# A change to a kernel

A Trainium2 kernel in raw Bass. Each change is traced through the code before it is run; then its result is given, and at the end why.

## The inputs

From the reference program:

~~~python
D_MODEL = 1024
BATCH = 1
SEQ = 256
DEPTH = 2
SC_WIDTH = D_MODEL // 2
SC_KERNEL = 3
MLA_HEADS = 8
MLA_NOPE = 64
MLA_ROPE = 32
MLA_V = 64
MLA_Q_RANK = 384
MLA_KV_RANK = 256
ROPE_BASE = 10000.0
Q_BLOCK = 128
IN_COLS = 3 * SC_WIDTH + MLA_Q_RANK + MLA_KV_RANK + MLA_ROPE
MIX_WIDTH = SC_WIDTH + MLA_HEADS * MLA_V
CONF_KERNEL = 31
CONF_WIDTH = D_MODEL
D_FF = 4 * D_MODEL
N_EVEN = (DEPTH + 1) // 2
N_ODD = DEPTH // 2
EPS = 1e-6
DEPTH_2 = 1
HEAD_DIM = 64
ROPE_THETA = 10000.0
NORM_EPS = 1e-6
NEG_INF = -1e30
DIFF_HEADS = 4
DIFF_V_DIM = 2 * HEAD_DIM
DIFF_WIDTH = DIFF_HEADS * DIFF_V_DIM
NSA_HEADS = 8
NSA_KV_GROUPS = 2
NSA_HEADS_PER_GROUP = NSA_HEADS // NSA_KV_GROUPS
NSA_WIDTH = NSA_HEADS * HEAD_DIM
KV_COLS = NSA_KV_GROUPS * HEAD_DIM
CMP_BLOCK = 32
CMP_STRIDE = 16
CMP_HIDDEN = 4 * HEAD_DIM
SLC_BLOCK = 64
SLC_TOPK = 16
WINDOW = 512
NSA_Q_BLOCK = 64
N_BRANCHES = 3
MIX_WIDTH_2 = DIFF_WIDTH + NSA_WIDTH
_drawn_inputs = setup_inputs
def setup_inputs(seed=0):
    out = dict(first_inputs(seed))
    for name, value in second_inputs(seed + 1).items():
        if name != "x":
            out[name + "_2"] = value
    return out
def setup_inputs(seed=0):
    import zlib
    import numpy as np
    out = dict(_drawn_inputs(seed))
    spreads = {}
    factors = {'even_q_norm': 8.0,
     'even_kv_norm': 7.534,
     'odd_b_pw1': 3.904,
     'odd_ln_b': 4.138,
     'lambda_q1_2': 200.0,
     'lambda_q2_2': 8.0,
     'lambda_k2_2': 8.0,
     'diff_subln_2': 3.244,
     'k_cmp_pos_2': 64.0,
     'v_cmp_pos_2': 4.585,
     'ffn_post_norm_2': 3.014,
     'lambda_k1_2': 8.0,
     'k_cmp_w1_2': 5.223,
     'k_cmp_w2_2': 5.025}
    for name, (base, spread) in spreads.items():
        noise = np.random.default_rng([zlib.crc32(name.encode()), seed]).standard_normal(out[name].shape)
        drawn = base * np.exp(spread * noise) if base else spread * noise
        out[name] = jnp.asarray(drawn.astype(out[name].dtype))
    for name, factor in factors.items():
        out[name] = (out[name] * factor).astype(out[name].dtype)
    return out
~~~

## The kernel

This version passes the check below. Parts that the changes do not touch are left out, as marked.

~~~python
from contextlib import ExitStack
import numpy as np
import concourse.bass as bass
from concourse import mybir
F32 = mybir.dt.float32
F32R = mybir.dt.float32r
BF16 = mybir.dt.bfloat16
I32 = mybir.dt.int32
ALU = mybir.AluOpType
ACT = mybir.ActivationFunctionType
AX = mybir.AxisListType.X
ds = bass.ds
P = 128
T = 256
M = T // P
# ... lines 16 to 27 left out
FFT = 128
BLOCKS = 3
# ... lines 30 to 32 left out
HD = 64
# ... lines 34 to 52 left out
def shape_constants():
# ... lines 54 to 57 left out
    inv = (1.0 / (np.float32(10000.0) ** (np.arange(0, HD, 2, dtype=np.float32) / np.float32(HD)))).astype(np.float32)
# ... lines 59 to 74 left out
    half = np.arange(1, FFT // 2)
    k = np.concatenate([half, half, [FFT // 2, 0]])
    is_sin = np.arange(FFT) // (FFT // 2 - 1) == 1
    is_sin[FFT - 2:] = False
    weight = np.where(np.arange(FFT) < FFT - 2, 2.0, 1.0) / FFT
    def wave(sin, at):
        angle = 2 * np.pi * ((np.outer(at, k)) % FFT) / FFT
        return np.where(sin[None, :], np.sin(angle), np.cos(angle))
    row = np.arange(P)
    tokens = (row, P + row, np.where(row < 64, P + row, row))
    both = np.arange(FFT) < FFT - 2
    for i, (first, end) in enumerate(SPANS):
        at = tokens[i] - (first - CONV_PAD)
        inside = (at >= 0) & (at < FFT)
        c[:, C_FWD + i * P:C_FWD + (i + 1) * P] = np.where(inside[:, None], wave(is_sin, at), 0.0)
        at = tokens[i] - first
        inside = (tokens[i] >= first) & (tokens[i] < end)
        g1 = wave(is_sin, at) * weight
        g2 = wave(~is_sin, at) * weight * np.where(is_sin, 1.0, -1.0) * both
# ... lines 94 to 99 stand in the diff
    c[0:TAPS, C_TAPS:C_TAPS + P] = 0.5 * wave(np.zeros(FFT, bool), t)
    c[0:TAPS, C_TAPS + P:C_TAPS + 2 * P] = 0.5 * wave(np.ones(FFT, bool), t) * both
    return c
STAGES = [("w_in_gate", 2), ("w_in_tall", 3), ("w_in_conv", 4), ("w_uq", 2), ("w_ukv", 1), ("w_out", 4),
          ("mlp0", 4 * MLP_BLOCKS), ("pw1", 8), ("pw2", 4), ("mlp1", 4 * MLP_BLOCKS),
          ("w_in_2", 12), ("cmp", 4), ("w_out_2", 4), ("ffn", 3 * FF_BLOCKS)]
FIRST = {}
_n = 0
for _name, _count in STAGES:
    FIRST[_name] = _n
# ... lines 110 to 112 left out
assert FIRST["ffn"] % RING == 0
# ... lines 114 to 126 left out
def two_blocks(nc, a, out):
    with ExitStack() as ctx:
# ... lines 129 to 131 left out
        def S(name):
            if name not in sems:
                sems[name] = ctx.enter_context(nc.semaphore(name))
            return sems[name]
# ... lines 136 to 140 left out
        hl2 = sb("hl2", [P, 5, 2 * T], F32R)
# ... lines 142 to 144 left out
        col = sb("col", [P, 1, P])
# ... lines 146 to 150 left out
        def AR(at, *dims, p=P, p0=0):
            n = int(np.prod(dims))
            v = arena[p0:p0 + p, at:at + n]
            if len(dims) == 2:
                return v.rearrange("p (a b) -> p a b", a=dims[0])
            if len(dims) == 3:
                return v.rearrange("p (a b c) -> p a b c", a=dims[0], b=dims[1])
            if len(dims) == 4:
                return v.rearrange("p (a b c d) -> p a b c d", a=dims[0], b=dims[1], c=dims[2])
            return v
# ... lines 161 to 176 left out
        zz = [AR(1536 * i, 2, BLOCKS, T) for i in range(2)]
        fwd_t, inv_t = AR(3072, BLOCKS, P), AR(3456, 2 * BLOCKS, P)
# ... lines 179 to 191 stand in the diff
        tok2 = AR(0, 2048)
        nqt = [v.rearrange("p (a b d) -> p a b d", a=4, b=3) for v in (
# ... lines 194 to 205 left out
        kcv = hl2[:, :, :].rearrange("p a b -> p (a b)")[:, 0:1088].rearrange("p (a i w) -> p a i w", a=2, i=2)
# ... lines 207 to 263 left out
        def vcol(name, i, n=1):
            return col[:, 0, VC[name] + i:VC[name] + i + n]
# ... lines 266 to 274 stand in the diff
            v = ps[:, bank:bank + 4, :].rearrange("p b (h t) -> p (b h) t", h=2)
            return v[:, k0:k0 + n, :]
# ... lines 277 to 295 left out
        pos_cols = col[:, 0, VC["kpos"]:VC["kpos"] + 32].rearrange("p (a j) -> p a j", a=2)
# ... lines 297 to 301 left out
        pw1 = a["odd_w_pw1"][0].rearrange("(k p) (h n) -> p k h n", p=P, h=2)
# ... lines 303 to 327 left out
        for c, (n0, n) in enumerate(W2C):
# ... lines 329 to 334 left out
        def slot_of(n):
            return n % RING if n < FIRST["ffn"] else (n - FIRST["ffn"]) % FF_RING
        def back(n):
            return RING if n < FIRST["ffn"] + FF_RING else FF_RING
        def width_of(n):
            return piece[n][0] * piece[n][1] if n in piece else PIECE
        def parts_of(n):
            if n in piece:
                return len(piece[n][2])
            if n < FIRST["ffn"]:
                return 1
            q = n - FIRST["ffn"]
            return 2 if q < 2 or (q < 2 + 3 * (FF_BLOCKS - 1) and (q - 2) % 3 < 2) else 1
        def landed_at(n):
            return 16 * sum(parts_of(q) for q in range(n + 1) if slot_of(q) == slot_of(n))
# ... lines 350 to 355 stand in the diff
                def load(n):
                    k, w, srcs = piece[n]
                    if n >= back(n):
                        sp.wait_ge(S("w_split"), n - back(n) + 1)
                    dst = pv(raw, n)
                    for i, src in enumerate(srcs):
                        part = w // len(srcs)
                        sp.dma_start(dst[:, :, i * part:(i + 1) * part], src).then_inc(S(f"landed{slot_of(n)}"), 16)
                def load_gain(s, src):
                    if s >= 4:
                        sp.wait_ge(S("gain_used"), max(s, 6) - 3)
                    sp.dma_start(gain[s % 4][:, :], src.partition_broadcast(P)).then_inc(S(f"gain{s % 4}"), 16)
# ... lines 368 to 370 left out
                def load_x(m):
                    sp.dma_start(x[:, m, :], a["x"][0, m * P:(m + 1) * P, :]).then_inc(S(f"x_in{m}"), 16)
                def load_half(n, j):
                    sp.dma_start(pv(raw, n)[:, 2 * j:2 * j + 2, :], piece[n][2][0][:, 2 * j:2 * j + 2, :])\
# ... lines 375 to 382 left out
                def small(dst, src, sem="small"):
                    sp.dma_start(dst, src).then_inc(S(sem), 16)
# ... lines 385 to 392 left out
                sp.dma_start(posi[:, :], a["positions"][0].rearrange("(m p) -> p m", p=P),
                              allow_slow_non_contiguous=True).then_inc(S("small"), 16)
                sp.dma_start(subln, a["diff_subln_2"][0].rearrange("(p o) -> p o", o=1),
                              allow_slow_non_contiguous=True).then_inc(S("small"), 16)
                at = 0
                for src in (a["even_q_norm"][0], a["even_kv_norm"][0], a["lambda_q1_2"][0],
                            a["lambda_k1_2"][0], a["lambda_q2_2"][0], a["lambda_k2_2"][0]):
                    n = src.shape[0]
                    small(bc[:, at:at + n], src.partition_broadcast(P))
                    at += n
                for u in range(2):
                    small(w2k[:, :, u, :], view_k(a["k_cmp_w2_2"][0]))
                small(w2v[:, :, :], view_k(a["v_cmp_w2_2"][0]))
# ... lines 406 to 411 left out
                def load_in_loop(n, i, per, src, cols=None):
                    slot = n % RING if per == 4 else (n - FIRST["ffn"]) % FF_RING
                    sp.wait_ge(S("w_split"), i * per + (n - (RING if per == 4 else FF_RING) + 1))
                    dst = raw[slot][:, :].rearrange("p (k n) -> p k n", k=src.shape[1])
                    if cols is not None:
                        dst = dst[:, :, cols[0]:cols[1]]
                    sp.dma_start(dst, src).then_inc(S(f"landed{slot}"), 16)
                def load_conv():
                    consts = a["shape_constants"]
                    small(arena[:, 3072:4224], consts[:, C_FWD:C_SEL], "dft_in")
                    small(sel_raw.rearrange("p i t -> p (i t)"), consts[:, C_SEL:C_TAPS], "dft_in")
# ... lines 423 to 436 stand in the diff
                            load_in_loop(n + h, turn, 4, mlp1[layer][:, 4 * h:4 * h + 4, ds(i * 512, 512)])
                    def down(n, i, turn):
# ... lines 439 to 441 left out
                    with sp.Fori(1, MLP_BLOCKS) as i:
                        up(n0 + 2 - 4, i, i)
                        down(n0 + 4 - 4, i - 1, i)
                    if layer == 0:
                        load_gain(4, gains[4])
# ... lines 447 to 455 stand in the diff
                load_mlp(1, FIRST["mlp1"])
                load_gain(9, gains[9])
                load_gain(10, gains[10])
                for n in range(FIRST["w_in_2"], FIRST["ffn"]):
                    load(n)
                f0 = FIRST["ffn"]
                def gate_up(n, i, turn):
                    for h in range(2):
                        for g, w in enumerate((w_gate, w_up)):
                            load_in_loop(n + h, turn, 3, w[:, 4 * h:4 * h + 4, ds(i * 256, 256)], (256 * g, 256 * g + 256))
                gate_up(f0, 0, 0)
                with sp.Fori(1, FF_BLOCKS) as i:
                    gate_up(f0 - 1, i, i)
                    load_in_loop(f0 + 1, i, 3, w_down[:, ds((i - 1) * 2, 2), :])
                sp.wait_ge(S("pe_piece"), f0)
                load_gain(11, gains[11])
                n = N_PIECES - 1
                sp.wait_ge(S("w_split"), n - FF_RING + 1)
                sp.dma_start(raw[slot_of(n)][:, :].rearrange("p (k n) -> p k n", k=2),
                             w_down[:, 2 * FF_BLOCKS - 2:2 * FF_BLOCKS, :]).then_inc(S(f"landed{slot_of(n)}"), 16)
                for m in range(M):
                    for h in range(2):
                        sp.wait_ge(S("x_new"), 4 * 5 + 2 * m + h + 1)
                        sp.dma_start(out[0, m * P:(m + 1) * P, 512 * h:512 * h + 512], x[:, m, 512 * h:512 * h + 512])\
                            .then_inc(S("stored"), 16)
                sp.wait_ge(S("stored"), 16 * 2 * M)
            @block.gpsimd
            def _(gp):
                me = Steps(gp, S("pool_step"))
                cursor = [0]
                def hi(n):
                    gp.wait_ge(S(f"landed{slot_of(n)}"), landed_at(n))
                    if n >= back(n):
                        gp.wait_ge(S("pe_piece"), n - back(n) + 1)
                    w = width_of(n)
                    gp.tensor_scalar(w_hi[slot_of(n)][:, 0:w], raw[slot_of(n)][:, 0:w], 1.0, 0.0,
                                     ALU.mult, ALU.add).then_inc(S("w_hi"), 1)
# ... lines 493 to 515 left out
                def row_rsqrt(dst, sums, m, eps=EPS):
                    squares[0] += 2
                    gp.wait_ge(S("ssq"), squares[0])
                    h = sums[:, 2 * m:2 * m + 1]
                    me.link(gp.tensor_scalar(h, h, sums[:, 2 * m + 1:2 * m + 2], eps, ALU.add, ALU.add))
                    gp.tensor_tensor(dst[:, m:m + 1], h, mhalf[:, 0:1], ALU.pow).then_inc(S("rstd"), 1)
                def one_over_square(m):
                    squares[0] += 2
                    gp.wait_ge(S("ssq"), squares[0])
# ... lines 525 to 578 left out
                means = ssx.rearrange("p (m h) -> p m h", m=M)[:, :, 0].unsqueeze(1).to_broadcast([P, 2, M])
# ... lines 580 to 588 left out
                for i, (gate, row) in enumerate(((gate_b, first_row), (gate_c, first_row_2))):
                    gp.wait_ge(S("wide_read"), 2 * i + 2)
                    factor = row.rearrange("p m t -> p (m t)").unsqueeze(1).to_broadcast([P, 4, T])
                    gp.tensor_tensor(gate, gate, factor, ALU.mult).then_inc(S("gate_scaled"), 1)
                gains_product(0, 1)
# ... lines 594 to 600 stand in the diff
                    gp.wait_ge(S("w_hi"), cursor[0])
                    hi_until(n0 + 7)
# ... lines 603 to 670 left out
            def _(dve):
                me = Steps(dve, S("dve_step"))
                link = me.link
                tt, stt, tsc = dve.tensor_tensor, dve.scalar_tensor_tensor, dve.tensor_scalar
# ... lines 675 to 696 left out
                def piece_done(n, turn=0, per=0):
                    dve.wait_ge(S("pe_piece"), turn * per + n + 1)
                def act_lo(src, k0, n, count, scale=1.0):
                    dve.wait_ge(S("act_hi"), count)
                    dst, high = act_hl[:, k0:k0 + n, T:2 * T], act_hl[:, k0:k0 + n, 0:T].bitcast(F32)
                    if scale == 1.0:
                        tt(dst, src, high, ALU.subtract).then_inc(S("act_lo"), 1)
                    else:
                        stt(dst, src, scale, high, ALU.mult, ALU.subtract).then_inc(S("act_lo"), 1)
# ... lines 706 to 713 left out
                def post_gain(m, h=None):
                    if m == 0:
# ... lines 716 to 720 left out
                        dve.wait_ge(S("ssq"), ssqs[0] + 1)
                        link(gain_half(0, 0))
                    else:
                        dve.wait_ge(S("ssq"), ssqs[0] + h + 1)
# ... lines 725 to 773 left out
                def low_tile(m, bank):
                    for k0 in range(0, KD, TILE_STEP[m]):
                        low_half(m, bank, k0)
                def boundary_later(s, last):
# ... lines 778 to 783 left out
                    dve.wait_ge(S("ssq"), base + 3)
# ... lines 785 to 787 left out
                    dve.wait_ge(S("ssq"), base + 4)
# ... lines 789 to 818 left out
                def boundary(s, last):
# ... lines 820 to 825 left out
                    low_tile(0, TURN_BANK[s])
                    post_gain(1, 1)
# ... lines 828 to 834 stand in the diff
                def rope(dst, src, cos, sin, ta, tb, half):
                    idx = (slice(None),) * (len(dst.shape) - 1)
                    first, second = idx + (slice(0, half),), idx + (slice(half, 2 * half),)
                    link(tt(ta, src, cos, ALU.mult))
                    link(tt(tb[first], src[second], sin[first], ALU.mult))
                    link(tt(tb[second], src[first], sin[second], ALU.mult))
                    return tt(dst, ta, tb, ALU.add)
                def first_lo_half(n, j):
                    dve.wait_ge(S("w_hi" if j else "front_hi"), n + 1)
                    c = slice(1024 * j, 1024 * j + 1024)
                    ins = tt(w_lo[n][:, c], raw[n][:, c], w_hi[n][:, c].bitcast(F32), ALU.subtract)
# ... lines 846 to 871 left out
                dve.tensor_copy(col[:, 0, 0:VROWS], ps[:, ACC + 3, 0:VROWS]).then_inc(S("cols_read"), 1)
# ... lines 873 to 881 left out
                dve.wait_ge(S("small"), 16 * 12)
# ... lines 883 to 980 left out
                tt(gate_b, gate_b, gate_c, ALU.mult).then_inc(S("ya"), 1)
# ... lines 982 to 1045 left out
                def gated(b):
                    for m in range(M):
                        dve.wait_ge(S("gate_tanh"), 2 * b + m + 1)
                        stt(nrm[:, m, T * b:T * b + T], eg[:, m, :], 1.0, ps[:, PW_BANKS[b][m], 0:T], ALU.add, ALU.mult)\
                            .then_inc(S("u"), 1)
                def filtered(b):
                    for i, blks in enumerate((slice(0, 2), slice(2, 3))):
                        dve.wait_ge(S("fwd"), 2 * b + i + 1)
                        if i == 0:
                            dve.wait_ge(S("pq_out"), 2)
                            if b >= 2:
# ... lines 1057 to 1082 stand in the diff
                for m in range(M):
                    row_stats(m, 1)
# ... lines 1085 to 1219 left out
                def compressed_shift():
# ... lines 1221 to 1229 left out
                    tt(pcv, pcv, cmx.unsqueeze(2).to_broadcast([P, 16, 15]), ALU.subtract).then_inc(S("cshift"), 1)
# ... lines 1231 to 1289 left out
                def silu_gate(i, first=False):
                    for j in range(2):
                        dve.wait_ge(S("ff_half"), 2 * i + j + 1)
                        dst = (gsum, usum)[j]
# ... lines 1294 to 1302 left out
                    tt(hb[:, 0:2, :], gsum, usum, ALU.mult).then_inc(S("ff_hidden"), 1)
# ... lines 1304 to 1330 left out
            def _(act):
# ... lines 1332 to 1334 left out
                def small(dst, src, sem="small"):
                    act.dma_start(dst, src).then_inc(S(sem), 16)
# ... lines 1337 to 1340 left out
                def piece_done(n, turn=0, per=0):
                    act.wait_ge(S("pe_piece"), turn * per + n + 1)
                def act_high(src, k0, n, scale=1.0):
                    f(act_hl[:, k0:k0 + n, 0:T], src, ACT.Copy, scale=scale).then_inc(S("act_hi"), 1)
                turns, outs = [0], [0]
                def hi(n):
                    act.wait_ge(S(f"landed{slot_of(n)}"), landed_at(n))
                    if n >= back(n):
                        act.wait_ge(S("pe_piece"), n - back(n) + 1)
                    act.wait_ge(S("w_hi"), n)
                    w = width_of(n)
                    f(w_hi[slot_of(n)][:, 0:w], raw[slot_of(n)][:, 0:w], ACT.Copy).then_inc(S("w_hi"), 1)
                squares = [0]
                def square(m, src, total, at=0):
                    squares[0] += 1
                    f(junk[:, m, at:at + src.shape[1]], src, ACT.Square, scale=1.0 / D ** 0.5, accum_out=total)\
                        .then_inc(S("ssq"), 1)
# ... lines 1358 to 1370 left out
                def high_tile(m, bank):
                    n = TILE_STEP[m]
                    for k0 in range(0, KD, n):
                        turns[0] += 1
                        act.wait_ge(S("turned"), turns[0])
                        f(act_hl[:, k0:k0 + n, m * P:(m + 1) * P], turned_part(bank, m, k0, n), ACT.Copy)\
                            .then_inc(S("act_hi"), 1)
# ... lines 1378 to 1381 left out
                def boundary_later(s, last):
# ... lines 1383 to 1385 left out
                    hi(last + 2)
                    high_tile(0, TURN_BANK[s])
                    post_square(1, 1, last)
                    if s == 4:
                        hi(last + 4)
                        x_squares(s, 0)
                        high_tile(1, TURN_BANK[s])
# ... lines 1393 to 1395 left out
                    high_tile(1, TURN_BANK[s])
                    hi(last + 3)
                    if s < 5:
                        hi(last + 4)
                    x_squares(s, 1)
                    act.wait_ge(S("ssq"), squares[0])
                def boundary(s, last):
                    post_square(0, 0, last)
                    post_square(0, 1, last)
                    x_squares(s, 0)
                    post_square(1, 0, last)
# ... lines 1407 to 1415 stand in the diff
                        act.wait_ge(S("turned"), turns[0])
                        act_high(turned(bank, 2 * j, 2), 2 * j, 2)
# ... lines 1418 to 1423 left out
                def first_high(i):
                    m, k0, n = FIRST_STEPS[i]
                    act.wait_ge(S("turned"), FIRST_TURNS.index(i) + 1)
                    for k in range(k0, k0 + n):
                        ins = f(act_hl[:, k, m * P:(m + 1) * P], first_turned(m, k), ACT.Copy, scale=gain_col[:, k:k + 1])
                    ins.then_inc(S("act_hi"), 1)
                def second_piece_half(j):
# ... lines 1431 to 1433 left out
                    f(w_hi[1][:, c], raw[1][:, c], ACT.Copy).then_inc(S("w_hi" if j else "front_hi"), 1)
# ... lines 1435 to 1477 left out
                for i, (k, n) in enumerate(((0, 2), (2, 2), (4, 1))):
                    act.wait_ge(S("lat_turned"), i + 1)
                    f(hl2[:, k:k + n, 0:T], turned(ACC, k, n), ACT.Copy).then_inc(S("lat_hi"), 1)
# ... lines 1481 to 1485 left out
                for m in range(M):
                    src = tall_out(ACC, m, NH * QKD).rearrange("p (h d) -> p h d", h=NH)[:, :, 0:NOPE]
                    f(qf[:, m, :, 0:NOPE], src, ACT.Copy).then_inc(S("q_nope"), 1)
# ... lines 1489 to 1492 left out
                f(kf[:, 0, :, 0:NOPE], kv_0[:, :, 0:NOPE], ACT.Copy).then_inc(S("kv_0"), 1)
                def queries_copied(j):
                    act.wait_ge(S("q_turned"), j + 1)
                    f(qT[0:QKD, 2 * j:2 * j + 2, :], ps[0:QKD, ACC + j, :].rearrange("p (h t) -> p h t", h=2),
                      ACT.Copy, scale=float(QKD) ** -0.5).then_inc(S("qT"), 1)
# ... lines 1498 to 1537 left out
                hi(c + 10)
                prob_turned(6)
                head_pair(1)
                prob_turned(7)
# ... lines 1542 to 1547 stand in the diff
                        for j in range(2):
                            if j == 0:
                                act.wait_ge(S("front_out"), blocks + i + 1)
                            else:
                                piece_done(n0 + 1 if turn is None else n0 + 3, 0 if turn is None else turn, 4)
                            if turn is not None:
                                act.wait_ge(S("hidden"), 2 * blocks + 2 * i - 1 + j)
                            f(htmp[:, 2 * j:2 * j + 2, :], ps[:, UP + 2 * j:UP + 2 * j + 2, T:2 * T], ACT.Copy)\
                                .then_inc(S("half_copied"), 1)
                    def hidden_hi(i, turn, dst=hl2, js=range(2)):
                        for j in js:
                            if turn is not None:
                                piece_done(n0 + 4 + j, turn, 4)
                            act.wait_ge(S("hidden"), 2 * blocks + 2 * i + j + 1)
                            f(dst[:, 2 * j:2 * j + 2, 0:T], hb[:, 2 * j:2 * j + 2, :], ACT.Copy).then_inc(S("hid_hi"), 1)
                    half_copy(0, None)
                    for j in range(2):
                        hidden_hi(0, None, js=(j,))
                        hi(n0 + 4 + j)
                    hi(n0 + 6)
                    with act.Fori(0, MLP_BLOCKS - 2) as i:
                        half_copy(i + 1, i)
                        hidden_hi(i + 1, i)
# ... lines 1571 to 1580 stand in the diff
                    act.wait_ge(S("pq"), j + 1)
                    f(pq[:, j, :], ps[:, FILTER[j]:FILTER[j] + 2, :].rearrange("p b n -> p (b n)"), ACT.Copy)\
# ... lines 1583 to 1590 stand in the diff
                        if b:
                            act.wait_ge(S("u"), 2 * b - 1 + m)
                        f(eg[:, m, :], ps[:, PW_BANKS[b][m], T:2 * T], ACT.Tanh, scale=0.5).then_inc(S("gate_tanh"), 1)
# ... lines 1594 to 1599 stand in the diff
                        .then_inc(S("normed_1"), 1)
                def z_even(k):
# ... lines 1602 to 1659 left out
                for m in range(M):
                    f(dv[:, m, :], ps[:, ACC + m, :], ACT.Copy, scale=mix_factor[:, m:m + 1]).then_inc(S("dv"), 1)
# ... lines 1662 to 1667 left out
                def hidden_out():
                    piece_done(FIRST["cmp"] + 3)
                    f(hpre, ps[0:67, ACC, :].rearrange("p (a n) -> p a n", a=2), ACT.Copy).then_inc(S("hpre"), 1)
# ... lines 1671 to 1696 left out
                def probs_turned(u):
# ... lines 1698 to 1702 left out
                    if u < DH:
                        f(pt2[u % 2][:, 0, :], ps[:, UP + 2, 0:384], ACT.Copy).then_inc(S("att_pT"), 1)
                    else:
                        f(pt2[(u - DH) % 4], ps[:, 4:6, 0:384], ACT.Copy).then_inc(S("att_pT"), 1)
# ... lines 1707 to 1757 left out
                def gate_half(i, turn):
# ... lines 1759 to 1767 left out
                    if turn is None:
                        act.wait_ge(S("spread"), 1)
                        f(factor_row, ps[:, ACC, 0:T], ACT.Copy).then_inc(S("factor_row"), 1)
                    act.wait_ge(S("ff_arg"), i + 1)
                    f(esum, esum, ACT.Tanh, scale=0.5).then_inc(S("ff_tanh"), 1)
                def ff_hi(i, dst=hl2):
                    act.wait_ge(S("ff_hidden"), i + 1)
                    f(dst[:, 0:2, 0:T], hb[:, 0:2, :], ACT.Copy, scale=0.5).then_inc(S("ff_hi"), 1)
# ... lines 1776 to 1790 left out
            def _(pe):
                def mm(o, l, r, start, stop):
                    return pe.matmul(o, l, r, start=start, stop=stop, skip_group_check=True)
# ... lines 1794 to 1826 left out
                def tall(n, bank, lhs, lhs_k0, first, last, k, cols, turn_=0, per=0, tiles=range(M), free=True, half=None, apart=2, split=512, low_last=False, k_waits=None):
# ... lines 1828 to 1833 left out
                    for parts in ((0, 2), (1,)) if low_last else ((0, 1, 2),):
                        if parts == (1,):
                            arrived(n, turn_, per)
                        for kk in range(k):
                            if k_waits:
                                need_lows(k_waits[kk])
                            for m in tiles:
                                h = lhs[:, lhs_k0 + kk, m * P:(m + 1) * P]
                                l = lhs[:, lhs_k0 + kk, T + m * P:T + (m + 1) * P]
                                for part in parts:
                                    lt, w = ((h, wh), (h, wl), (l, wh))[part]
# ... lines 1845 to 1853 left out
                def tall_by_tile(n, lhs, first=False, waits=None, turn_bank=None):
# ... lines 1855 to 1874 left out
                def turn_m(bank, m):
                    for j in range(2):
                        turn_half(bank, m, j)
# ... lines 1878 to 1886 left out
                def wide_by_tile(n, turn_bank, out=False):
# ... lines 1888 to 1894 left out
                    for m in range(M):
                        if m == 1:
                            turn_half(turn_bank, 1, 1)
                        for h in range(2):
                            pe.wait_ge(S("w_hi"), n + h + 1)
                            wh = pv_hl(w_hi, n + h)
                            for kk in range(4):
# ... lines 1902 to 1904 left out
                                for c in range(4):
                                    ins = mm(by_tile(ps[:, UP + c, :], m), wh[:, kk, c * P:(c + 1) * P],
# ... lines 1907 to 1916 left out
                def turn_normed():
                    for k in range(KD):
                        for m in range(M):
                            if k == 0:
                                keep_warm(SPEC + 1, 10 if m == 0 else 4)
                            if m == 0:
                                pe.wait_ge(S("normed"), normed[0] + k // 4 + 1)
                            elif k < 6:
                                pe.wait_ge(S("normed_1"), k // 4 + 1)
# ... lines 1926 to 1931 stand in the diff
                                pe.wait_ge(S("z_odd" if k % 2 else "z"), k // 2 - 1)
                            ins = turn(z_bank(k)[:, m * P:(m + 1) * P], nrm[:, m, k * P:(k + 1) * P])
# ... lines 1934 to 1948 left out
                def first_highs(h, kk, m):
                    wh, k = pv_hl(w_hi, n + h), 4 * h + kk
                    pe.wait_ge(S("front_hi" if kk < 2 else "w_hi"), h + 1)
                    need_lows(next(i + 1 for i, (m_, k0, n_) in enumerate(FIRST_STEPS) if m_ == m and k0 <= k < k0 + n_))
# ... lines 1953 to 2090 left out
                tall_by_tile(FIRST["w_out"] + 1, [(act_hl, 2), (act_hl, 4), (act_hl, 6)],
                             waits=[("act_lo", lows[0] + 4), None, ("act_lo", lows[0] + 6)], turn_bank=TURN_BANK[1])
                lows[0] += 6
                def mlp(n0, s):
# ... lines 2095 to 2102 left out
                    def down(n, i, per, first):
                        for h in range(2):
                            tall(n + h, ACC, hl2, 2 * h, first and h == 0, False, 2, 1024, i, per)
# ... lines 2106 to 2116 left out
                    tall(n0 + 4 * last, ACC, hl2, 0, False, False, 2, 1024)
                    tall_by_tile(n0 + 4 * last + 1, [(hl2, 2), (act_hl, 0), (act_hl, 2)],
# ... lines 2119 to 2129 stand in the diff
                            tile_lows(m, 4 * h + kk)
# ... lines 2131 to 2138 stand in the diff
                    arrived(n)
                    for m in range(M):
                        ins = pw_part(n, h, m, PW_BANKS[b][m], (0, 1, 2))
                    ins.then_inc(S("pe_piece"), 1)
                def filter_of(j):
                    for h in range(2):
                        ins = mm(ps[:, FILTER[j] + h, :], taps_t[h][:, j, :], taps_w[h][:, 512 * h:512 * h + 512], True, True)
                    ins.then_inc(S("pq"), 1)
                def forward(b):
                    pe.wait_ge(S("u"), 2 * b + 2)
                    if b == 0:
                        pe.wait_ge(S("pq_out"), 2)
                    else:
                        pe.wait_ge(S("zz"), 2 * b)
                    for blk in range(BLOCKS):
                        if blk == MIDDLE:
                            pe.wait_ge(S("u_mid"), 2 * b + 2)
                        src = u_mid if blk == MIDDLE else nrm[:, blk, T * b:T * b + T]
                        ins = mm(ps[:, SPEC + blk // 2, T * (blk % 2):T * (blk % 2) + T], fwd_t[:, blk, :], src,
                                 blk in (0, MIDDLE), True)
                        if blk:
# ... lines 2160 to 2200 stand in the diff
                ins.then_inc(S("pe_piece"), 1)
# ... lines 2202 to 2214 stand in the diff
                        pw(b + 1, 1)
                    if b:
# ... lines 2217 to 2220 left out
                tall_by_tile(FIRST["pw2"] + 1, [(act_hl, 2), (act_hl, 4), (act_hl, 6)],
                             waits=[("act_lo", lows[0] + j) for j in (3, 4, 5)], turn_bank=TURN_BANK[3])
# ... lines 2223 to 2225 left out
                def narrow(j, m, low):
                    w = pv((w_hi, w_lo)[low], n + j)
                    for kk in range(2):
                        at = act_hl[:, 2 * j + kk, :]
                        for t0 in (0,) if low else (0, T):
                            lt = at[:, t0 + m * P:t0 + (m + 1) * P]
                            for i, (c0, c1) in enumerate(((0, 512), (512, 792))):
                                ins = mm(ps[:, ACC + 2 * m + i, 0:c1 - c0], lt, w[:, kk, c0:c1],
# ... lines 2234 to 2388 left out
                def compressed_kv():
                    pe.wait_ge(S("hidc"), 1)
                    pe.wait_ge(S("small"), 16 * 12)
# ... lines 2392 to 2469 left out
                tall_by_tile(FIRST["w_out_2"] + 1, [(act_hl, 2), (act_hl, 4), (act_hl, 6)],
                             waits=[None, None, ("act_lo", lows[0])], turn_bank=TURN_BANK[5])
# ... lines 2472 to 2514 left out
~~~

## The check

Each version is built for the chip and then run in the instruction-level simulator with its race detector on. The run must end, and the outputs must be finite and agree with the reference within bounds. A version can fail by a data race, a semaphore race, a deadlock, NaN or inf, wrong values, a read of memory that it has not written, or a refusal by the build. The simulator fills memory that was never written with NaN and refuses most reads of bytes that still belong to an earlier tile.

## Change 1, to the kernel above

~~~diff
--- before.py
+++ after.py
@@ -94,6 +94,8 @@
         for j, g in enumerate((g1, g2)):
             col = C_INV + (2 * i + j) * P
             c[:, col:col + P] = np.where(inside[:, None], g, 0.0).T
+            if j == 1:
+                c[FFT - 1, col:col + P] = inside
     for i in range(2):
         c[[32 * i, 64 + 32 * i], C_SEL + i * P:C_SEL + (i + 1) * P] = 1.0
     t = np.arange(TAPS)
@@ -179,13 +181,13 @@
         u_mid = AR(4224, T)
         taps_t = [AR(4608, 2, P, p=TAPS, p0=p0) for p0 in (0, 64)]
         taps_w = [AR(4864, D, p=TAPS, p0=p0) for p0 in (0, 64)]
-        rawb = AR(5888, 2048)
+        pw_rows = AR(5888, 4, 2, 256)
+        raw_pw2 = AR(10240, 512)
         sel_raw = AR(7936, 2, P)
         pq = AR(8192, 2, D)
         eg = AR(10240, 2, T)
-        bias_pw1 = hl2[:, 0:2, :].rearrange("p a n -> p (a n)")
-        bias_rest = hl2[:, 2:4, :].rearrange("p a n -> p (a n)")
-        bias_pw2, bias_dw = bias_rest[:, 0:512], bias_rest[:, 512:1024]
+        bias_pw2 = hl2[:, 0, :]
+        FREE = FFT - 2
         sel = hl2[:, 4, 0:2 * P].rearrange("p (i t) -> p i t", i=2)
         zb = AR(0, 8, T)
         eb = AR(7152, 8, T)
@@ -266,9 +268,10 @@
         ps = ctx.enter_context(nc.psum_tensor("ps", [P, 8, 512], F32))
         ACC, UP = 0, 4
         TURN_BANK = (ACC, ACC, ACC, ACC, UP, ACC)
-        PW_BANKS = ((4, 5), (1, 3), (4, 5), (4, 5))
+        PW_BANKS = ((4, 5), (1, 3), (4, 5), (1, 3))
         SPEC = 6
-        FILTER = (SPEC, ACC)
+        FILTER = (ACC, ACC + 2)
+        SECOND_BANK = (None, ACC, UP, ACC, UP, ACC)
         def tall_out(bank, m, width=1024):
             return ps[:, bank + 2 * m:bank + 2 * m + 2, :].rearrange("p b n -> p (b n)")[:, 0:width]
         def turned(bank, k0, n):
@@ -350,6 +353,10 @@
         def pv(tile, n):
             k, w = piece[n][0:2]
             return tile[slot_of(n)][:, 0:k * w].rearrange("p (k n) -> p k n", k=k)
+        def bias_rows(queue, b):
+            src = a["odd_b_dw"][0, T * b:T * b + T].partition_broadcast(2)
+            for blk in range(BLOCKS):
+                queue.dma_start(zz[b % 2][FREE:P, 1, blk, :], src).then_inc(S(f"bias_rows{b % 2}"), 16)
         with nc.Block() as block:
             @block.sync
             def _(sp):
@@ -423,14 +430,10 @@
                     for h in range(2):
                         small(taps_t[h].rearrange("p i t -> p (i t)"), consts[0:TAPS, C_TAPS:C_ALL], "dft_in")
                         small(taps_w[h], a["odd_w_dw"][0], "dft_in")
-                    b_pw1 = a["odd_b_pw1"].rearrange("o (h b n) -> o b h n", h=2, b=4)
                     sp.wait_ge(S("bias_zero"), 1)
                     for p0 in range(0, P, 32):
                         r = p0 // 32 % 2
-                        row = rawb[p0:p0 + 1, :]
-                        small(row[:, 0:1024].rearrange("p (b h n) -> p b h n", b=2, h=2), b_pw1[:, 2 * r:2 * r + 2], "dft_in")
-                        small(row[:, 1024:1536], a["odd_b_pw2"][:, 512 * r:512 * r + 512], "dft_in")
-                        small(row[:, 1536:2048], a["odd_b_dw"][:, 512 * r:512 * r + 512], "dft_in")
+                        small(raw_pw2[p0:p0 + 1, :], a["odd_b_pw2"][:, 512 * r:512 * r + 512], "dft_in")
                 def load_mlp(layer, n0):
                     def up(n, i, turn):
                         for h in range(2):
@@ -447,9 +450,16 @@
                         load_conv()
                     down(n0 + 4 * MLP_BLOCKS - 2, MLP_BLOCKS - 1, 0)
                 load_mlp(0, FIRST["mlp0"])
+                for h in range(2):
+                    small(pw_rows[:, :, h, :], a["odd_b_pw1"][0, 1024 * h:1024 * h + 1024]
+                          .rearrange("(b n) -> b n", b=4).partition_broadcast(P), "dft_in")
                 load_gain(5, gains[5])
                 load_gain(6, gains[6])
                 for n in range(FIRST["pw1"], FIRST["mlp1"]):
+                    if n == FIRST["pw1"] + 4:
+                        sp.wait_ge(S("ssq"), 16)
+                        for b in range(2):
+                            bias_rows(sp, b)
                     load(n)
                 load_gain(7, gains[7])
                 load_gain(8, gains[8])
@@ -594,7 +604,7 @@
                 def mlp(n0, s):
                     hi_until(n0 + 3)
                     if s == 0:
-                        gp.memset(rawb, 0.0).then_inc(S("bias_zero"), 1)
+                        gp.memset(raw_pw2, 0.0).then_inc(S("bias_zero"), 1)
                     else:
                         gains_product(2, 7)
                     cursor[0] = n0 + 7
@@ -828,7 +838,7 @@
                     post_add(1)
                     lo_half(last + 2, 0)
                     pre_tile(1, g + 1)
-                    low_tile(1, TURN_BANK[s])
+                    low_tile(1, SECOND_BANK[s])
                     lo_half(last + 2, 1)
                     norms[0] += 2
                     dve.sem_inc(S("gain_used"), 2)
@@ -1057,26 +1067,24 @@
                                 dve.wait_ge(S("inv"), 2 * (b - 2) + 2)
                         n = blks.stop - blks.start
                         spec = ps[:, SPEC + i, 0:n * T].rearrange("p (k t) -> p k t", k=n)
-                        for j in range(2):
-                            filt = pq[:, j, T * b:T * b + T].unsqueeze(1).to_broadcast([P, n, T])
-                            ins = tt(zz[b % 2][:, j, blks, :], spec, filt, ALU.mult)
+                        for j, k in enumerate((P, FREE)):
+                            filt = pq[0:k, j, T * b:T * b + T].unsqueeze(1).to_broadcast([k, n, T])
+                            ins = tt(zz[b % 2][0:k, j, blks, :], spec[0:k], filt, ALU.mult)
                         ins.then_inc(S("zz"), 1)
-                def bias_low(i, dst):
-                    dve.wait_ge(S("bias_hi"), i + 1)
-                    tt(dst[64:P, :], rawb[64:P, 1024 * i:1024 * i + 1024], dst[64:P, :].bitcast(F32),
+                def bias_low():
+                    dve.wait_ge(S("bias_hi"), 1)
+                    tt(bias_pw2[64:P, :], raw_pw2[64:P, :], bias_pw2[64:P, :].bitcast(F32),
                        ALU.subtract).then_inc(S("bias_lo"), 1)
                 def row_stats(m, h):
                     dve.wait_ge(S("inv"), 2 * (2 * h + 1) + m + 1)
                     link(dve.bn_stats(bns[:, m, h, :], ps[:, ACC + 2 * m + h, :]))
                 n = FIRST["pw1"]
-                bias_low(0, bias_pw1)
+                bias_low()
                 lo_until(n + 3)
                 for b in range(4):
                     gated(b)
                     lo_until(n + 2 * b + 4)
                     filtered(b)
-                    if b == 0:
-                        bias_low(1, bias_rest)
                     lo_until(n + 2 * b + 5)
                 row_stats(0, 0)
                 row_stats(1, 0)
@@ -1407,9 +1415,8 @@
                     high_tile(0, TURN_BANK[s])
                     post_square(1, 1, last)
                     x_squares(s, 1)
-                    high_tile(1, TURN_BANK[s])
-                    for n in range(last + 3, min(last + 4, FIRST["ffn"] + 2) + 1):
-                        hi(n)
+                    high_tile(1, SECOND_BANK[s])
+                    hi(last + 3)
                 def high_of_turned(bank, pairs):
                     for j in range(pairs):
                         turns[0] += 1
@@ -1542,6 +1549,10 @@
                 head_pair(2)
                 head_pair(3)
                 boundary_later(1, FIRST["mlp0"] - 1)
+                def pw_bias(b):
+                    for m in range(M):
+                        f(ps[:, PW_BANKS[b][m], :], pw_rows[:, b].rearrange("p h n -> p (h n)"), ACT.Copy)\
+                            .then_inc(S("pw_bias"), 1)
                 def mlp(n0, s):
                     blocks = MLP_BLOCKS * s
                     def half_copy(i, turn):
@@ -1571,10 +1582,11 @@
                     half_copy(MLP_BLOCKS - 1, MLP_BLOCKS - 2)
                     hidden_hi(MLP_BLOCKS - 1, None, act_hl)
                     if s == 0:
-                        act.wait_ge(S("dft_in"), 16 * 18)
+                        act.wait_ge(S("dft_in"), 16 * 12)
                         f(sel, sel_raw, ACT.Copy)
                         piece_done(n0 + 4 * MLP_BLOCKS - 4)
-                        f(bias_pw1, rawb[:, 0:1024], ACT.Copy).then_inc(S("bias_hi"), 1)
+                        f(bias_pw2, raw_pw2, ACT.Copy).then_inc(S("bias_hi"), 1)
+                        pw_bias(0)
                     (boundary if s == 0 else boundary_later)(2 * s + 2, n0 + 4 * MLP_BLOCKS - 1)
                 mlp(FIRST["mlp0"], 0)
                 def filter_out(j):
@@ -1583,8 +1595,10 @@
                         .then_inc(S("pq_out"), 1)
                 filter_out(0)
                 filter_out(1)
-                piece_done(FIRST["pw1"] - 3)
-                f(bias_rest, rawb[:, 1024:2048], ACT.Copy).then_inc(S("bias_hi"), 1)
+                act.wait_ge(S("pq_out"), 2)
+                pw_bias(1)
+                hi(FIRST["pw1"] + 3)
+                act.wait_ge(S("bias_lo"), 1)
                 for b in range(4):
                     piece_done(FIRST["pw1"] + 2 * b + 1)
                     for m in range(M):
@@ -1594,6 +1608,11 @@
                     for m, half in enumerate((slice(64, P), slice(0, 64))):
                         act.wait_ge(S("u"), 2 * b + m + 1)
                         f(u_mid[half, :], nrm[half, m, T * b:T * b + T], ACT.Copy).then_inc(S("u_mid"), 1)
+                    if b < 2:
+                        pw_bias(b + 2)
+                    else:
+                        act.wait_ge(S("inv"), 2 * (b - 2) + 2)
+                        bias_rows(act, b)
                 act.wait_ge(S("ln_shift"), 1)
                 for h in (slice(0, 512), slice(512, 768)):
                     f(nrm[:, 1, h], tall_out(ACC, 1)[:, h], ACT.Identity, bias=ln_shift, scale=rstd[:, 1:2])\
@@ -1926,6 +1945,8 @@
                             else:
                                 pe.wait_ge(S("normed_last"), 1)
                             if m == 1 and k in (4, 6):
+                                if k == 4:
+                                    pe.wait_ge(S("bias_lo"), 1)
                                 for b in (range(3) if k == 4 else (3,)):
                                     mm(ps[:, ACC + b, :], sel[:, b % 2, :], bias_pw2, True, False)
                             if m == 0 and k >= 4:
@@ -2119,11 +2140,7 @@
                                  waits=[None, ("hid_lo", done + 1), ("hid_lo", done + 2)],
                                  turn_bank=TURN_BANK[2 * s + 2])
                 mlp(FIRST["mlp0"], 0)
-                def pw_bias(b):
-                    for m in range(M):
-                        mm(ps[:, PW_BANKS[b][m], :], sel[:, b // 2, :], bias_pw1[:, 512 * (b % 2):512 * (b % 2) + 512],
-                           b > 0, False)
-                def pw_part(n, h, m, bank, parts, by_lows=False, first=False):
+                def pw_part(n, h, m, bank, parts, by_lows=False):
                     wh, wl = pv_hl(w_hi, n), pv_hl(w_lo, n)
                     for kk in range(4):
                         if by_lows:
@@ -2131,8 +2148,7 @@
                         high = act_hl[:, 4 * h + kk, m * P:(m + 1) * P]
                         low = act_hl[:, 4 * h + kk, T + m * P:T + (m + 1) * P]
                         for lt, w in [((high, wh), (low, wh), (high, wl))[i] for i in parts]:
-                            ins = mm(ps[:, bank, :], lt, w[:, kk, :], first, h == 1 and kk == 3)
-                            first = False
+                            ins = mm(ps[:, bank, :], lt, w[:, kk, :], False, h == 1 and kk == 3)
                     return ins
                 def pw(b, h):
                     n = FIRST["pw1"] + 2 * b + h
@@ -2160,41 +2176,41 @@
                             ins.then_inc(S("fwd"), 1)
                 def inverse(b):
                     q, at = b // 2, T * (b % 2)
-                    if b % 2 == 0:
-                        pe.wait_ge(S("bias_lo"), 2)
-                        for m in range(M):
-                            mm(ps[:, ACC + 2 * m + q, :], sel[:, q, :], bias_dw, True, False)
                     def direct(m):
                         for j in range(2):
                             ins = mm(ps[:, ACC + 2 * m + q, at:at + T], inv_t[:, 2 * m + j, :], zz[b % 2][:, j, m, :],
-                                     False, True)
+                                     b % 2 == 0 and j == 0, True)
                         return ins
+                    pe.wait_ge(S(f"bias_rows{b % 2}"), 16 * BLOCKS * (b // 2 + 1))
                     pe.wait_ge(S("zz"), 2 * b + 1)
                     direct(0)
+                    if b % 2 == 0:
+                        direct(1)
                     pe.wait_ge(S("zz"), 2 * b + 2)
                     for j in range(2):
                         for m, half in enumerate((slice(64, P), slice(0, 64))):
                             ins = mm(ps[half, ACC + 2 * m + q, at:at + T], inv_t[:, 2 * MIDDLE + j, half],
                                      zz[b % 2][:, j, MIDDLE, :], False, True)
-                            if j and m == 0:
+                            if j and (m == 0 or b % 2 == 0):
                                 ins.then_inc(S("inv"), 1)
-                    direct(1).then_inc(S("inv"), 1)
+                    if b % 2:
+                        direct(1).then_inc(S("inv"), 1)
                 n = FIRST["pw1"]
                 for m in range(M):
                     if m == 1:
-                        pe.wait_ge(S("dft_in"), 16 * 18)
+                        pe.wait_ge(S("dft_in"), 16 * 12)
                         filter_of(0)
-                        turn_m(ACC, 1)
+                        turn_m(SECOND_BANK[2], 1)
                         filter_of(1)
                     for h in range(2):
                         pe.wait_ge(S("w_hi"), n + h + 1)
-                        pw_part(n + h, h, m, PW_BANKS[0][m], (0, 1), by_lows=True, first=h == 0)
+                        if h == 0:
+                            pe.wait_ge(S("pw_bias"), m + 1)
+                        pw_part(n + h, h, m, PW_BANKS[0][m], (0, 1), by_lows=True)
                     if m == 0:
                         arrived(n)
                         pw_part(n, 0, 0, PW_BANKS[0][0], (2,))
                 pw_part(n, 0, 1, PW_BANKS[0][1], (2,)).then_inc(S("pe_piece"), 1)
-                pe.wait_ge(S("bias_lo"), 1)
-                pw_bias(0)
                 arrived(n + 1)
                 for m in range(M):
                     ins = pw_part(n + 1, 1, m, PW_BANKS[0][m], (2,))
@@ -2202,13 +2218,7 @@
                 lows[0] += TILE_LOWS
                 for b in range(4):
                     if b < 3:
-                        if b == 2:
-                            pe.wait_ge(S("u"), 6)
-                        if b == 1:
-                            pe.wait_ge(S("u"), 2)
-                        if b == 0:
-                            pe.wait_ge(S("pq_out"), 2)
-                        pw_bias(b + 1)
+                        pe.wait_ge(S("pw_bias"), 2 * (b + 2))
                         pw(b + 1, 0)
                     forward(b)
                     if b < 3:
~~~

### Trace

1. Hunks in order.
- Constants: row 127 of each j=1 inverse matrix becomes `inside`.
- Layout: `rawb` becomes `pw_rows` (arena 5888 to 7936) and `raw_pw2` (10240 to 10752); `bias_pw2` becomes `hl2[:, 0, :]`.
- Banks: `PW_BANKS[3]` (1,3), `FILTER` (0,2), `SECOND_BANK[2]` = UP.
- `bias_rows`: DMA into partitions 126 and 127 of `zz`.
- sync: fewer small loads, `pw_rows` loads, and an `ssq` wait of 16.
- gpsimd: memset target.
- vector: `low_tile` bank, `filtered` limited to 126 rows at j=1, one `bias_low`.
- scalar: `high_tile` bank, `hi(last + 4)` moved, `pw_bias` into PSUM, second `bias_rows`.
- tensor: bias matmuls and start flags removed, `inverse` reshaped, new waits.

2. `dft_in`. `load_conv` issues 2 constant loads, 2×2 tap loads and 4 `raw_pw2` rows, 10 in all; the two `pw_rows` loads make 12. Both waits are `16 * 12`. The last two are issued after the last `down` of mlp0, whose slots need earlier splits only. ACT's next wait, `piece_done(n0 + 4 * MLP_BLOCKS - 4)`, already needs late pieces. No cycle appears.

3. Is the PSUM seed legal? ScalarE writes fp32, a 4-byte dtype. The PSUM page of the Trainium skill says such a write leaves `has_written` alone, and a non-start matmul adds only where the bit is set. For b=0, banks 4 and 5 last held the MLP up products. `half_copy` reads columns T:2T and hidden uses 0:T, so the products are 512 wide and bits cover the bank. For b=1, banks 1 and 3 were last written by `filter_of`, h=1 of j=0 and j=1: 512 columns, all 128 outputs, start True. Bits are set. Seeds 2 and 3 land in (4,5) and (1,3), where `pw` ran without start, so bits stay set. `pw_part` passes False always. The seed survives.

4. Seed ordering. `pw_bias(0)` follows `hidden_hi` of the last block, which waits on the last `hidden`, so the up results are consumed. `pw_bias(1)` follows `pq_out` 2. `pw_bias(b + 2)` follows `u` 2b+1 and 2b+2, when `gated(b)` has read both banks. PE waits m+1 first, then 4, 6, 8 for pw(1), pw(2), pw(3); each seed increments by 2. Counts match, and each new seed is ordered behind its previous reader.

5. Does turned tile 1 in UP hit the seed in banks 4 and 5? `turned_part` is not printed. The old code ran `turn_m(ACC, 1)` then `filter_of(1)` into banks 0 and 1 with no wait between, which is only sound if tile 1 lies in bank+2 and bank+3. With UP that is 6 and 7. The seed banks are clear. `filter_of(0)` writes 0 and 1 after `pw_part` for m=0 with `by_lows`, so tile 0's lows have been taken. `filter_of(1)` writes 2 and 3 after turning tile 1, whose normalisation follows the read of the MLP output there. `forward(0)` writes 6 and 7 after m=1 of `pw_part` consumed its lows. DVE, ACT and PE all name `SECOND_BANK[2]`; entries 1, 3, 4, 5 equal `TURN_BANK`.

6. pw(3) in (1,3) against `inverse`. inverse(0) and (1) use q=0, banks 0 and 2. inverse(2) uses 1 and 3 and comes after forward(3), which waits `u` 8, so gated(3) has read them. The order is closed.

7. Accumulation in `inverse`. Even b: `direct(0)` and `direct(1)` start at j=0 on columns 0:256, clear the whole bank's bits, and j=1 adds; the middle halves add. Odd b: columns 256:512 have clear bits, so the first write overwrites. For m=1 the middle writes partitions 0 to 63 first, then `direct(1)` adds there and overwrites 64 to 127; halves match quadrants. `inv` grows by 2 either way: both middle matmuls for even b, middle m=0 plus `direct(1)` for odd.

8. Depthwise bias. Indices 126 and 127 of g2 were zero through `both`; now row 127 is `inside` and row 126 stays 0, so the two broadcast rows add the bias once. Each token belongs to one span, as otherwise the convolution itself would be doubled. `filtered` leaves rows 126 and 127 at j=1 alone, and every block in both buffers gets rows. Row count: three DMAs per buffer, 48, then 96 for b=2 and 3; PE waits `48 * (b // 2 + 1)`. ACT's refill waits `inv` 2 or 4, so old rows were read, and its increments cannot meet the earlier wait.

9. Can ACT's `inv` wait hang? At b=2 it needs inverse(0), which PE issues in iteration 1 with operands already made. At b=3 it needs inverse(1), issued in iteration 2 after forward(2), which needs `u_mid` 6, given before. No cycle.

10. `raw_pw2` shares 10240 with `eg`. `eg` is first written after `act.wait_ge(S("bias_lo"), 1)`, and `bias_low` is the last reader. The memset's earlier occupant of that range is in lines left out. Rows 0, 32, 64, 96 hold halves 0, 1, 0, 1, matching `sel`. `hl2[:, 0]` is free after the piece wait.

11. `pw_rows`: `[P, b, h, n]` holds b_pw1 at 1024h+256b, so columns 0:256 are values and 256:512 gates, as before. `eb` overlaps it only in a later stage.

12. Moved `hi(pw1 + 3)`. DVE's `lo_until(n + 3)` comes after `bias_low`, and ACT splits before waiting on `bias_lo`. PE needs that piece only in pw(1,1). The filter outputs before it need pieces pw1 and pw1+1 only. No hang.

13. `ssq` of 16 on sync. `row_rsqrt` takes 2 per tile, so a boundary gives about 8; two boundaries before pw1+4 give 16, so the wait is reachable. What occupies arena 0 to 3072 until then is not printed, so an early write cannot be shown.

14. The riskiest new access is the ScalarE seed beneath non-start matmuls; full-width earlier writes and the `pw_bias` waits close it. Remaining doubt is in unseen arena occupants and `keep_warm` banks. The forecast is a pass.

Verdict before the run: it passes the check (chance of passing: 73 in 100).

### Result

The version passed the check. It also gave the right result on a Trainium2 chip.

## Why change 1 passed

A near version failed with a semaphore race:

~~~text
SemaphoreRace: Activation (I-2379) increments semaphore 120:bias_rows from 144 to 160 and is not ordered after PE (I-4558)'s wait for it >= 144, which can be met by Activation (I-2366) (incremented it to 112), Activation (I-2367) (incremented it to 128), Activation (I-2368) (incremented it to 144) and also by Activation (I-2367) (incremented it to 128), Activation (I-2368) (incremented it to 144) and this update: on hardware the wait may pass after either.
~~~

From that version to this one:

~~~diff
--- before.py
+++ after.py
@@ -357,5 +357,5 @@
             src = a["odd_b_dw"][0, T * b:T * b + T].partition_broadcast(2)
             for blk in range(BLOCKS):
-                queue.dma_start(zz[b % 2][FREE:P, 1, blk, :], src).then_inc(S("bias_rows"), 16)
+                queue.dma_start(zz[b % 2][FREE:P, 1, blk, :], src).then_inc(S(f"bias_rows{b % 2}"), 16)
         with nc.Block() as block:
             @block.sync
@@ -453,5 +453,5 @@
                 for h in range(2):
                     small(pw_rows[:, :, h, :], a["odd_b_pw1"][0, 1024 * h:1024 * h + 1024]
-                          .rearrange("(b n) -> b n", b=4).partition_broadcast(P), "pw_rows")
+                          .rearrange("(b n) -> b n", b=4).partition_broadcast(P), "dft_in")
                 load_gain(5, gains[5])
                 load_gain(6, gains[6])
@@ -1583,9 +1583,8 @@
                     hidden_hi(MLP_BLOCKS - 1, None, act_hl)
                     if s == 0:
-                        act.wait_ge(S("dft_in"), 16 * 10)
+                        act.wait_ge(S("dft_in"), 16 * 12)
                         f(sel, sel_raw, ACT.Copy)
                         piece_done(n0 + 4 * MLP_BLOCKS - 4)
                         f(bias_pw2, raw_pw2, ACT.Copy).then_inc(S("bias_hi"), 1)
-                        act.wait_ge(S("pw_rows"), 16 * 2)
                         pw_bias(0)
                     (boundary if s == 0 else boundary_later)(2 * s + 2, n0 + 4 * MLP_BLOCKS - 1)
@@ -2183,5 +2182,5 @@
                                      b % 2 == 0 and j == 0, True)
                         return ins
-                    pe.wait_ge(S("bias_rows"), 16 * BLOCKS * max(b + 1, 2))
+                    pe.wait_ge(S(f"bias_rows{b % 2}"), 16 * BLOCKS * (b // 2 + 1))
                     pe.wait_ge(S("zz"), 2 * b + 1)
                     direct(0)
@@ -2200,5 +2199,5 @@
                 for m in range(M):
                     if m == 1:
-                        pe.wait_ge(S("dft_in"), 16 * 10)
+                        pe.wait_ge(S("dft_in"), 16 * 12)
                         filter_of(0)
                         turn_m(SECOND_BANK[2], 1)
~~~

The easiest break is the refill of `zz` rows 126 and 127. The DMAs of b=0 and 1 come from sync, those of b=2 and 3 from the ScalarE queue.

In the near version all used `S("bias_rows")`: 6 × 16 = 96 from sync, then 144 after b=2 and 192 after b=3. PE waited for `16 * BLOCKS * max(b + 1, 2)`, so 144 before `inverse(2)`. The b=3 refill waits only for `inv` 4, that is `inverse(1)`. It can therefore be in flight before PE passes 144. The message names this: I-2379 raises 144 to 160, and 128, 144 and this update can also meet the wait.

The deciding rule is in the message, and the Trainium skill's DMA page states it too: two DMAs in flight on one semaphore can fill each other's count; the page's advice is one semaphore per in-flight slot.

`S(f"bias_rows{b % 2}")` gives each `zz` buffer a count of 48, then 96. The refill of b=2 waits for `inv` 2, after `inverse(0)` passed its 48. That of b=3 waits for `inv` 4, after `inverse(1)` passed its 48. The next three increments on each semaphore are all needed for 96, so none can stand in for another.

The ScalarE seed under `pw_part` is sound as well: `filter_of` and the MLP left the bits set across those banks.

The trace in hindsight. The forecast was right. Step 8 decided it: two semaphores, 48 then 96, and refills behind `inv` 2 or 4, so "its increments cannot meet the earlier wait". That is the very fault the near version had, though step 14 named the seed as the riskiest access.

Recounted: `dft_in` 12 × 16, seed waits 2, 4, 6, 8, and `inv` 2 per b all agree.

Step 13 guessed the `ssq` total ("about 8") and left the early arena occupants open. Step 10 left the memset's predecessor open, and step 5 inferred the layout of `turned_part` from the old code. The pass settles these for the simulator's checks; the correct chip run shows no harm there.

To carry over. When a DMA refills one of two alternating buffers, check that the next buffer's DMA starts only after the consumer's wait for this one has passed, or only after all the increments that this wait counts; if neither holds, and the wait does not take the total of both, they must not share a semaphore.
